# A change to a kernel

A Trainium2 kernel in Tile for eight cores. Each change is traced through the code before it is run; then its result is given, and at the end why.

## The reference

~~~python
import jax, jax.numpy as jnp
from jax import lax
import numpy as np
D_MODEL = 2048
BATCH = 1
SEQ = 512
DEPTH = 1
CHUNK = 64
Q_BLOCK = 128
SB_HEADS = 8
SB_HEAD_DIM = 128
SB_WIDTH = SB_HEADS * SB_HEAD_DIM
SA_HEADS = 8
SA_HEAD_DIM = 128
SA_WIDTH = SA_HEADS * SA_HEAD_DIM
IDX_HEADS = 16
IDX_DIM = 64
TOPK_MAX = 256
RMS_EPS = 1e-6
IN_WIDTH = 4 * SB_WIDTH + 4 * SA_WIDTH + IDX_HEADS * IDX_DIM + IDX_DIM + IDX_HEADS + 2 * D_MODEL
kernel_name = "hybrid_stickbreak_dsa_gated_block"
def _split_points():
    sizes = [SB_WIDTH] * 4 + [SA_WIDTH] * 4 + [IDX_HEADS * IDX_DIM, IDX_DIM, IDX_HEADS, D_MODEL, D_MODEL]
    return [int(c) for c in np.cumsum(sizes)[:-1]]
def rms_norm(x, g):
    xf = x.astype(jnp.float32)
    y = xf * lax.rsqrt(jnp.mean(xf * xf, axis=-1, keepdims=True) + RMS_EPS)
    return (y * g.astype(jnp.float32)).astype(x.dtype)
def alibi_slopes(n_heads):
    return jnp.exp2(-8.0 * (jnp.arange(n_heads, dtype=jnp.float32) + 1.0) / n_heads)
def stick_breaking_attention(q, k, v):
    b, s, h, dh = q.shape
    scale = dh ** -0.5
    kpos = jnp.arange(s)
    def block(i):
        start = i * Q_BLOCK
        qb = lax.dynamic_slice_in_dim(q, start, Q_BLOCK, axis=1)
        qpos = start + jnp.arange(Q_BLOCK)
        z = jnp.einsum('bqhd,bshd->bhqs', qb, k).astype(jnp.float32) * scale
        strict = kpos[None, :] < qpos[:, None]
        log_keep = jnp.where(strict, jax.nn.log_sigmoid(-z), 0.0)
        after = lax.cumsum(log_keep, axis=3, reverse=True) - log_keep
        w = jnp.where(strict, jnp.exp(jax.nn.log_sigmoid(z) + after), 0.0)
        return jnp.einsum('bhqs,bshd->bqhd', w.astype(v.dtype), v)
    out = lax.map(block, jnp.arange(s // Q_BLOCK))
    return jnp.moveaxis(out, 0, 1).reshape(b, s, h, dh)
def indexed_sparse_attention(q, k, v, q_idx, k_idx, w_idx):
    b, s, h, dh = q.shape
    n_sel = min(TOPK_MAX, s // 4)
    kpos = jnp.arange(s)
    slopes = alibi_slopes(h)
    def block(i):
        start = i * Q_BLOCK
        qpos = start + jnp.arange(Q_BLOCK)
        visible = kpos[None, :] < (qpos[:, None] // CHUNK + 1) * CHUNK
        qi = lax.dynamic_slice_in_dim(q_idx, start, Q_BLOCK, axis=1)
        wi = lax.dynamic_slice_in_dim(w_idx, start, Q_BLOCK, axis=1).astype(jnp.float32) * IDX_HEADS ** -0.5
        dots = jnp.einsum('bqhd,bsd->bqhs', qi, k_idx).astype(jnp.float32) * IDX_DIM ** -0.5
        score = jnp.einsum('bqhs,bqh->bqs', jax.nn.relu(dots), wi)
        score = jnp.where(visible[None], score, -jnp.inf)
        top_val, top_idx = lax.top_k(score, n_sel)
        valid = jnp.isfinite(top_val)
        kg = jax.vmap(lambda kk, ii: kk[ii])(k, top_idx)
        vg = jax.vmap(lambda vv, ii: vv[ii])(v, top_idx)
        qb = lax.dynamic_slice_in_dim(q, start, Q_BLOCK, axis=1)
        logits = jnp.einsum('bqhd,bqkhd->bhqk', qb, kg).astype(jnp.float32) * dh ** -0.5
        dist = jnp.abs(qpos[None, :, None] - top_idx).astype(jnp.float32)
        logits = logits - slopes[None, :, None, None] * dist[:, None]
        logits = jnp.where(valid[:, None], logits, -jnp.inf)
        p = jax.nn.softmax(logits, axis=-1)
        return jnp.einsum('bhqk,bqkhd->bqhd', p.astype(v.dtype), vg)
    out = lax.map(block, jnp.arange(s // Q_BLOCK))
    return jnp.moveaxis(out, 0, 1).reshape(b, s, h, dh)
def setup_float32(seed: int = 0) -> dict:
    key = jax.random.key(0)
    ks = jax.random.split(key, 7)
    x = jax.random.normal(ks[0], (BATCH, SEQ, D_MODEL), jnp.float32)
    norm_gain = 1.0 + 0.01 * jax.random.normal(ks[1], (DEPTH, D_MODEL), jnp.float32)
    w_in = jax.random.normal(ks[2], (DEPTH, D_MODEL, IN_WIDTH), jnp.float32) * D_MODEL ** -0.5
    w_branch_sb = jax.random.normal(ks[3], (DEPTH, SB_WIDTH, D_MODEL), jnp.float32) * SB_WIDTH ** -0.5
    w_branch_sa = jax.random.normal(ks[4], (DEPTH, SA_WIDTH, D_MODEL), jnp.float32) * SA_WIDTH ** -0.5
    w_out = jax.random.normal(ks[5], (DEPTH, D_MODEL, D_MODEL), jnp.float32) * D_MODEL ** -0.5
    final_norm_gain = 1.0 + 0.01 * jax.random.normal(ks[6], (D_MODEL,), jnp.float32)
    return {"x": x, "norm_gain": norm_gain, "w_in": w_in, "w_branch_sb": w_branch_sb,
            "w_branch_sa": w_branch_sa, "w_out": w_out, "final_norm_gain": final_norm_gain}
def reference_float32(x, norm_gain, w_in, w_branch_sb, w_branch_sa, w_out, final_norm_gain):
    b, s, _ = x.shape
    h = x
    splits = _split_points()
    for layer in range(DEPTH):
        u = rms_norm(h, norm_gain[layer])
        proj = jnp.einsum('bsd,de->bse', u, w_in[layer])
        (q_sb, k_sb, v_sb, z_sb, q_sa, k_sa, v_sa, z_sa,
         q_ix, k_ix, w_ix, g_sb, g_sa) = jnp.split(proj, splits, axis=-1)
        o_sb = stick_breaking_attention(q_sb.reshape(b, s, SB_HEADS, SB_HEAD_DIM),
                                        k_sb.reshape(b, s, SB_HEADS, SB_HEAD_DIM),
                                        v_sb.reshape(b, s, SB_HEADS, SB_HEAD_DIM))
        y_sb = jnp.einsum('bse,ed->bsd', o_sb.reshape(b, s, SB_WIDTH) * jax.nn.silu(z_sb), w_branch_sb[layer])
        o_sa = indexed_sparse_attention(q_sa.reshape(b, s, SA_HEADS, SA_HEAD_DIM),
                                        k_sa.reshape(b, s, SA_HEADS, SA_HEAD_DIM),
                                        v_sa.reshape(b, s, SA_HEADS, SA_HEAD_DIM),
                                        q_ix.reshape(b, s, IDX_HEADS, IDX_DIM), k_ix, w_ix)
        y_sa = jnp.einsum('bse,ed->bsd', o_sa.reshape(b, s, SA_WIDTH) * jax.nn.silu(z_sa), w_branch_sa[layer])
        mixed = jax.nn.sigmoid(g_sb) * y_sb + jax.nn.sigmoid(g_sa) * y_sa
        h = h + jnp.einsum('bsd,de->bse', mixed, w_out[layer])
    return rms_norm(h, final_norm_gain)
_drawn_inputs = setup_float32
def setup_float32(seed=0):
    import zlib
    import numpy as np
    out = dict(_drawn_inputs(seed))
    spreads = {}
    factors = {'norm_gain': 3.462, 'final_norm_gain': 5.574}
    for name, (base, spread) in spreads.items():
        noise = np.random.default_rng([zlib.crc32(name.encode()), seed]).standard_normal(out[name].shape)
        drawn = base * np.exp(spread * noise) if base else spread * noise
        out[name] = __import__('jax').numpy.asarray(drawn.astype(out[name].dtype))
    for name, factor in factors.items():
        out[name] = (out[name] * factor).astype(out[name].dtype)
    return out
def setup_inputs():
    return {k: jnp.asarray(v).astype(jnp.bfloat16) for k, v in setup_float32(0).items()}
def reference(**inputs):
    out = reference_float32(**{k: v.astype(jnp.float32) for k, v in inputs.items()})
    return jax.tree.map(lambda v: v.astype(jnp.bfloat16), out)
~~~

## The kernel

This version passes the check below. Parts that the changes do not touch are left out, as marked.

~~~python
import numpy as np
import concourse.bass as bass
from concourse import mybir
from concourse.masks import make_identity
BF = mybir.dt.bfloat16
F32 = mybir.dt.float32
ACT = mybir.ActivationFunctionType
ALU = mybir.AluOpType
AX = mybir.AxisListType
GROUPS = [list(range(8))]
NEG = -1.0e30
GONE = -3.0e38
GONE_T = -2.0e38
def input_shard_spec():
    cols = ("core_a", "core_b", "hbm")
    return {
        "x": (None, cols, None),
        "w_branch_sb": (None, None, cols),
        "w_branch_sa": (None, None, cols),
        "w_out": (None, None, cols),
        "final_norm_gain": (cols,),
    }
def kernel(tc, ins, outs):
    nc = tc.nc
    x, w_in, out = ins["x"][0], ins["w_in"][0], outs[0][0]
    P, S, D, KT = 128, 512, 2048, 16
    wv_all = w_in.rearrange("(k p) c -> p k c", p=P)
    pid_s = nc.sync.partition_id()
    slopes = np.exp2(-(np.arange(8, dtype=np.float32) + 1.0))
    cst_np = np.zeros((8, P, 4), np.float32)
    cst_np[:, :, 0] = slopes[:, None]
    cst_np[:, :, 1] = (64.0 * (np.arange(8) + 1.0))[:, None]
    cst_d = nc.inline_tensor(cst_np, name="percore")
    with tc.sbuf_pool(name="const", bufs=1) as cp, tc.sbuf_pool(name="act", bufs=1) as ap, \
            tc.sbuf_pool(name="wts", bufs=4) as wp, tc.sbuf_pool(name="tmp", bufs=2) as tp, \
# ... lines 36 to 45 stand in the diff
                nc.gpsimd.tensor_copy(out=t[0:1, 0, 0:1], in_=after)
# ... lines 47 to 60 stand in the diff
        order = tc.manual_schedule(engines={ET.PE, ET.Activation, ET.DVE, ET.Pool, ET.SP})
        order.__enter__()
        warm = atp.tile([P, S], F32, tag="at", name="warm")
# ... lines 64 to 94 stand in the diff
            def send_x(c):
                return cc.remote_dma_broadcast_einops(xR[:, c].rearrange("p r k f -> p r (k f)"), xov[:, c],
                                                      remote_sem=cc.sems[c], repeat="R p f -> S p R f")
            inc = [send_x(0), send_x(1)]
            identf = cp.tile([P, P], F32, name="identf")
            make_identity(nc, identf[:])
            onesf = cp.tile([P, P], F32, name="onesf")
            nc.gpsimd.memset(onesf[:], 1.0)
            epst = cp.tile([P, 16], F32, name="epst")
# ... lines 104 to 111 stand in the diff
            return xR[:, k // 4, :, k % 4, :]
        xT = cp.tile([P, KT, S], BF, tag="big_b", name="xT")
        def gain_x(k, eng):
            dst = xT[:, k, :].rearrange("p (r f) -> p r f", r=8)
            if eng == "v":
                nc.vector.tensor_scalar(out=dst, in0=xr(k), scalar1=gT[:, k:k + 1], scalar2=None, op0=ALU.mult)
            else:
                nc.scalar.activation(out=dst, in_=xr(k), func=ACT.Copy, scale=gT[:, k:k + 1])
        ssq_t = cp.tile([64, 16], F32, name="ssq")
# ... lines 121 to 151 stand in the diff
        nc.gpsimd.tensor_tensor(out=ipair[:], in0=identf[:, 0:64], in1=identf[:, 64:128], op=ALU.add)
        dist = cp.tile([P, S], F32, name="dist")
        nc.gpsimd.iota(dist[:], pattern=[[-1, S]], base=384, channel_multiplier=1,
# ... lines 155 to 164 stand in the diff
        for c in range(4):
            for k in range(4 * c, 4 * c + 4):
                for l in range(2):
                    nc.tensor.matmul(ps_qi[:], lhsT=wq2[:, l, k, :], rhs=xr(k), start=(k == 0 and l == 0),
                                     stop=(k == KT - 1 and l == 1))
            if c < 3:
                gain_x(4 * c, "a")
                gain_x(4 * c + 1, "a")
                gain_x(4 * c + 2, "v")
                gain_x(4 * c + 3, "v")
            if c == 2:
# ... lines 176 to 181 stand in the diff
                nc.tensor.matmul(pk[0:80, 0:64], lhsT=w_kw[:, k, :], rhs=xg2[:, l, k, :],
                                 start=(l == 0 and k == 0), stop=(l == 1 and k == KT - 1))
        kf = ap.tile([64, 64], F32, name="kf")
        nc.vector.tensor_tensor(out=kf[:], in0=pk[0:64, 0:64], in1=rown[0:64, :], op=ALU.mult)
        khl = ap.tile([64, 2, 64], BF, name="khl")
        nc.vector.tensor_copy(out=khl[:, 0, :], in_=kf[:])
        nc.vector.tensor_tensor(out=khl[:, 1, :], in0=kf[:], in1=khl[:, 0, :], op=ALU.subtract)
# ... lines 189 to 219 stand in the diff
            i4 = sum(cc.remote_dma_broadcast_einops(xresT[:, j], xo[:].rearrange("p (s j) f -> p j s f", s=8)[:, j],
# ... lines 221 to 226 stand in the diff
        gate_mark = qhl[0:1, 1, 0:1]
        w_qsb = load_w(0, after=gate_mark)
        w_v = cp.tile([P, KT, 2, P], BF, tag="big_c", name="w_v")
        nc.gpsimd.tensor_copy(out=w_v[0:1, 0, 0, 0:1], in_=gate_mark)
        nc.sync.dma_start(out=w_v[:, :, 0, :], in_=wv_all[:, :, bass.ds(pid_s * P + 2048, P)])
        nc.gpsimd.tensor_copy(out=w_v[0:1, 0, 1, 0:1], in_=gate_mark)
        nc.sync.dma_start(out=w_v[:, :, 1, :], in_=wv_all[:, :, bass.ds(pid_s * P + 6144, P)])
        w_zsb = load_w(3072, after=gate_mark)
        w_ksa = load_w(5120, after=gate_mark)
        w_qsa = load_w(4096)
        w_zsa = load_w(7168)
        wg = [load_w((G_SB if i < 2 else G_SA) + (i % 2) * P, stride=256) for i in range(4)]
        clock = [0.0]
        deferred = []
        def defer(us, fn):
            deferred.append((clock[0] + us, len(deferred), fn))
        def run_deferred():
            while True:
                due = sorted([d for d in deferred if d[0] <= clock[0]])
                if not due:
                    return
                deferred.remove(due[0])
                due[0][2]()
        def scaled(ps, out_ap, scale=1.0):
            raw = tp.tile([P, S], F32, tag="raw", name="raw")
            nc.scalar.activation(out=raw[:], in_=ps[:], func=ACT.Copy, scale=scale)
            nc.gpsimd.tensor_tensor(out=out_ap, in0=raw[:], in1=rbc, op=ALU.mult)
        def proj(w, name, done):
            ps = mmp.tile([P, S], F32, tag="mm", name="ps_" + name)
            for k in range(KT):
                nc.tensor.matmul(ps[:], lhsT=w[:, k, :], rhs=xT[:, k, :], start=(k == 0), stop=(k == KT - 1))
                yield 0.262
            done(ps)
        HS = 128.0 ** -0.5
        res = {}
        def qk(w, name, scale):
            t = ap.tile([P, S], BF, name=name)
            res[name] = t
            return proj(w, name, lambda ps: scaled(ps, t[:], scale))
        def zproj(w, name):
            t = ap.tile([P, S], F32, name=name)
            res[name] = t
            def done(ps):
                zt = tp.tile([P, S], F32, tag="e0", name="zt")
                scaled(ps, zt[:])
                def act():
                    th = tp.tile([P, S], F32, tag="zth", name="zth")
                    nc.scalar.activation(out=th[:], in_=zt[:], func=ACT.Tanh, scale=0.5)
                    nc.gpsimd.tensor_tensor(out=th[:], in0=th[:], in1=zt[:], op=ALU.mult)
                    nc.gpsimd.tensor_tensor(out=t[:], in0=th[:], in1=zt[:], op=ALU.add)
# ... lines 277 to 279 left out
        def gate(i):
            t = gts[i // 2][:, i % 2, :]
            def done(ps):
                nc.vector.tensor_tensor(out=t, in0=ps[:], in1=rbc, op=ALU.mult)
                defer(1.5, lambda: nc.scalar.activation(out=t, in_=t, func=ACT.Tanh, scale=0.5))
            return proj(wg[i], "g%d" % i, done)
        v = ap.tile([P, 4, 2, P], BF, name="v")
        rstd = cp.tile([P, 16], F32, name="rstd")
        def vproj():
            for tp2 in range(2):
                ps = mmp.tile([P, 2, 256], F32, tag="mm", name="ps_v")
                for tt in range(2):
                    t = tp2 * 2 + tt
                    for k in range(KT):
                        nc.tensor.matmul(ps[:, tt, :], lhsT=xT[:, k, t * P:(t + 1) * P],
                                         rhs=w_v[:, k, :, :].rearrange("p a b -> p (a b)"),
                                         start=(k == 0), stop=(k == KT - 1))
                        yield 0.131
                for tt in range(2):
                    t = tp2 * 2 + tt
                    nc.scalar.activation(out=v[:, t, :, :].rearrange("p a b -> p (a b)"), in_=ps[:, tt, :],
                                         func=ACT.Copy, scale=rstd[:, t:t + 1])
        queue = [qk(w_ksb, "k_sb", 1.0), qk(w_qsb, "q_sb", HS), vproj(), zproj(w_zsb, "z_sb"),
                 qk(w_ksa, "k_sa", 1.0), qk(w_qsa, "q_sa", HS), zproj(w_zsa, "z_sa"),
                 gate(0), gate(1), gate(2), gate(3)]
        queue_left = [len(queue)]
        def fill(us):
            end = clock[0] + us
            while clock[0] < end - 0.01:
                if not queue:
                    clock[0] = end
                    run_deferred()
                    return
                try:
                    clock[0] += next(queue[0])
                except StopIteration:
                    queue.pop(0)
                run_deferred()
        def fill_until(n):
            while len(queue) > n:
                try:
                    clock[0] += next(queue[0])
# ... lines 322 to 341 stand in the diff
            lq = qst[:, j, :, :].rearrange("p a b -> p (a b)")
            nc.tensor.matmul(dp[:], lhsT=lq, rhs=kst[:, :, 0, :], start=True, stop=False)
            nc.tensor.matmul(dp[:], lhsT=lq, rhs=kst[:, :, 1, :], start=False, stop=True)
            rl = tp.tile([P, S], F32, tag="rl", name="rl")
            nc.scalar.activation(out=rl[:], in_=dp[:], func=ACT.Relu)
            if j == 0:
                nc.vector.tensor_scalar(out=accs[:], in0=rl[:], scalar1=wsel[:, 0:1], scalar2=None, op0=ALU.mult)
# ... lines 349 to 359 stand in the diff
            m8 = tp.tile([64, 8], F32, tag="m8", name="m8")
            nc.vector.max(out=m8[:], in_=work[:])
            nc.vector.match_replace(out=work[:], in_to_replace=m8[:], in_values=work[:], imm_value=GONE)
        osb = accp.tile([P, S], F32, tag="acc", name="osb")
        wts = {}
        def pv_transpose(pt, t, eng):
            tps = tpp.tile([P, 4, P], BF, tag="tps", name="ptps")
            for kb in range(t + 1):
                nc.tensor.transpose(tps[:, kb, :], pt[:, kb * P:(kb + 1) * P], ident[:])
            pT = tp.tile([P, 4, P], BF, tag="pT", name="pT")
            if eng == "a":
                nc.scalar.copy(out=pT[:, 0:t + 1, :], in_=tps[:, 0:t + 1, :])
            else:
                nc.vector.tensor_copy(out=pT[:, 0:t + 1, :], in_=tps[:, 0:t + 1, :])
            return pT
        def pv(pT, t, b, ops):
            for kb in range(t + 1):
                nc.tensor.matmul(ops[:, t * P:(t + 1) * P], lhsT=v[:, kb, b, :], rhs=pT[:, kb, :], start=(kb == 0),
                                 stop=(kb == t))
        def sb_first(t):
            n = (t + 1) * P
            zp = atp.tile([P, S], F32, tag="at", name="zp")
            nc.tensor.matmul(zp[:, 0:n], lhsT=res["q_sb"][:, t * P:(t + 1) * P], rhs=res["k_sb"][:, 0:n], start=True,
                             stop=True)
            kp = tp.tile([P, S], F32, tag="kp", name="kp")
            nc.scalar.activation(out=kp[:, 0:n], in_=zp[:, 0:n], func=ACT.Sigmoid, scale=-1.0)
            sg = tp.tile([P, S], F32, tag="sg", name="sg")
            nc.scalar.activation(out=sg[:, 0:n], in_=zp[:, 0:n], func=ACT.Sigmoid)
            for m, other in ((kp, 1.0), (sg, 0.0)):
                nc.gpsimd.affine_select(out=m[:, n - P:n], in_=m[:, n - P:n], pattern=[[-1, P]],
                                        compare_op=ALU.is_gt, fill=other, base=0, channel_multiplier=1)
            wts[t] = (kp, sg)
        def sb_scan(t):
            n = (t + 1) * P
            kp, sg = wts[t]
            af = tp.tile([P, S], F32, tag="af", name="af")
            nc.gpsimd.memset(af[:, n - 1:n], 1.0)
            nc.vector.tensor_tensor_scan(out=af[:, 0:n - 1][:, ::-1], data0=kp[:, 1:n][:, ::-1],
                                         data1=kp[:, 1:n][:, ::-1], initial=1.0, op0=ALU.mult, op1=ALU.bypass)
            wt = tp.tile([P, S], BF, tag="wt", name="wt")
            nc.gpsimd.tensor_tensor(out=wt[:, 0:n], in0=sg[:, 0:n], in1=af[:, 0:n], op=ALU.mult)
            wts[t] = wt
        def sb_last(t):
            pT = pv_transpose(wts[t], t, "a")
            fill(0.8)
            pv(pT, t, 0, osb)
        gob = cp.tile([P, 2, 8, S], BF, tag="big_d", name="gob")
        gosb, gosa = gob[:, 0], gob[:, 1]
        def sb_send():
            go_sb = ap.tile([P, S], BF, name="go_sb")
            nc.vector.scalar_tensor_tensor(out=go_sb[:], in0=osb[:], scalar=0.25, in1=res["z_sb"][:], op0=ALU.mult,
                                           op1=ALU.mult)
            with tc.collective(replica_groups=GROUPS, shared_outs=[gosb], sems=1, stream="osb") as cc:
                i1 = cc.remote_dma_broadcast_einops(gosb, go_sb[:], remote_sem=cc.sems[0], repeat="R p f -> S p R f")
                cc.wait_inc(cc.sems[0], i1, acquire=[gosb])
        def exp_table():
# ... lines 416 to 423 stand in the diff
            for f, *args in plan.get(i, []):
                f(*args)
        msk = ap.tile([64, S], BF, name="msk")
        nc.vector.scalar_tensor_tensor(out=msk[:], in0=work[:], scalar=GONE_T, in1=nv[:], op0=ALU.is_gt, op1=ALU.max)
        mk = cp.tile([P, 9, S], BF, tag="big_e", name="mk")
        with tc.collective(replica_groups=GROUPS, shared_outs=[mk[:]], sems=1, stream="mask") as cc:
            i1 = cc.remote_dma_broadcast_einops(mk[0:64, 1:9, :], msk[:], remote_sem=cc.sems[0],
                                                repeat="R p f -> S p R f")
            i1 += cc.remote_dma_broadcast_einops(mk[64:128, 0:8, :], msk[:], remote_sem=cc.sems[0],
                                                 repeat="R p f -> S p R f")
            cc.wait_inc(cc.sems[0], i1, acquire=[mk[:]])
        sb_send()
        wb = []
        for nm in ("w_branch_sb", "w_branch_sa"):
            t = cp.tile([P, 8, 256], BF, tag="t_" + nm, name=nm)
            nc.gpsimd.tensor_copy(out=t[0:1, 0, 0:1], in_=gate_mark)
            nc.sync.dma_start(out=t[:], in_=ins[nm][0].rearrange("(k p) c -> p k c", p=P))
            wb.append(t)
        wo = cp.tile([P, KT, 256], BF, tag="big_c", name="wo")
        nc.sync.dma_start(out=wo[:], in_=ins["w_out"][0].rearrange("(k p) c -> p k c", p=P))
        fg = cp.tile([P, 256], BF, name="fg")
        nc.gpsimd.tensor_copy(out=fg[0:1, 0:1], in_=gate_mark)
        nc.sync.dma_start(out=fg[:], in_=ins["final_norm_gain"][:].partition_broadcast(P))
        fill(3.0)
        mrall = cp.tile([P, 4, 8, 2, P], BF, tag="big_a", name="mrall")
        for h in range(4):
            nc.vector.tensor_copy(out=mrall[0:1, h, 0, 0, 0:1], in_=msk[0:1, 0:1])
        osa = accp.tile([P, S], F32, tag="acc", name="osa")
        sa = {}
        def sa_logits(t):
            n = (t + 1) * P
            lp = atp.tile([P, S], F32, tag="at", name="lp")
            nc.tensor.matmul(lp[:, 0:n], lhsT=res["q_sa"][:, t * P:(t + 1) * P], rhs=res["k_sa"][:, 0:n], start=True,
                             stop=False)
            nc.tensor.matmul(lp[:, 0:n], lhsT=esel[:], rhs=mk[:, 2 * t + 1, 0:n], start=False, stop=True)
            lg = tp.tile([P, S], F32, tag="af", name="lg")
            mxt = tp.tile([P, 1], F32, tag="mxt", name="mxt")
            nc.vector.tensor_tensor_reduce(out=lg[:, 0:n], in0=lp[:, 0:n], in1=bias[:, 384 - P * t:384 - P * t + n],
                                           scale=1.0, scalar=GONE, op0=ALU.subtract, op1=ALU.max, accum_out=mxt[:])
            nmx = tp.tile([P, 1], F32, tag="nmx", name="nmx")
            nc.vector.tensor_scalar(out=nmx[:], in0=mxt[:], scalar1=-1.0, scalar2=None, op0=ALU.mult)
            pe = tp.tile([P, S], BF, tag="pe", name="pe")
            sm = tp.tile([P, 1], F32, tag="sm", name="sm")
            nc.scalar.activation(out=pe[:, 0:n], in_=lg[:, 0:n], func=ACT.Exp, bias=nmx[:], accum_out=sm[:])
            sa[t] = (pe, sm)
        def sa_norm(t):
            n = (t + 1) * P
            pe, sm = sa[t]
            rs = tp.tile([P, 1], F32, tag="rs", name="rs")
            nc.vector.reciprocal(out=rs[:], in_=sm[:])
            p2 = tp.tile([P, S], BF, tag="p2", name="p2")
            nc.vector.tensor_scalar(out=p2[:, 0:n], in0=pe[:, 0:n], scalar1=rs[:], scalar2=None, op0=ALU.mult)
# ... lines 476 to 478 left out
        fill(1.6)
# ... lines 480 to 482 left out
        pT0 = pv_transpose(sa[0], 0, "v")
        fill(0.5)
        sa_logits(3)
        pT1 = pv_transpose(sa[1], 1, "v")
        pv(pT0, 0, 1, osa)
        sa_norm(2)
        fill(1.0)
        pv(pT1, 1, 1, osa)
        pT2 = pv_transpose(sa[2], 2, "v")
        sa_norm(3)
        fill(1.0)
        pv(pT2, 2, 1, osa)
        pT3 = pv_transpose(sa[3], 3, "v")
        fill(0.8)
        pv(pT3, 3, 1, osa)
        go_sa = ap.tile([P, S], BF, name="go_sa")
        nc.vector.scalar_tensor_tensor(out=go_sa[:], in0=osa[:], scalar=0.25, in1=res["z_sa"][:], op0=ALU.mult,
                                       op1=ALU.mult)
        with tc.collective(replica_groups=GROUPS, shared_outs=[gosa], sems=1, stream="osa") as cc:
            i1 = cc.remote_dma_broadcast_einops(gosa, go_sa[:], remote_sem=cc.sems[0], repeat="R p f -> S p R f")
            cc.wait_inc(cc.sems[0], i1, acquire=[gosa])
        fill_until(0)
        fill(5.0)
        parts = {}
        def branch(b, q):
            ts = slice(q * P, (q + 1) * P)
            ps = mmp.tile([P, S], F32, tag="mm", name="ps_y")
            pv2 = ps[:, 0:256].rearrange("p (d f) -> p d f", d=2)
            for dt in range(2):
                for r in range(8):
                    nc.tensor.matmul(pv2[:, dt, :], lhsT=wb[b][:, r, dt * P:(dt + 1) * P], rhs=gob[:, b, r, ts],
                                     start=(r == 0), stop=(r == 7))
            t1 = tp.tile([P, 2, P], F32, tag="t%d" % b, name="t%d" % b, bufs=3 if b == 0 else 2)
            nc.vector.scalar_tensor_tensor(out=t1[:], in0=gts[b][:, :, ts], scalar=1.0, in1=pv2, op0=ALU.add,
                                           op1=ALU.mult)
            parts[b, q] = t1
        def mix(q):
            mx = ap.tile([P, 2, P], BF, name="mx%d" % q)
            nc.vector.tensor_tensor(out=mx[:], in0=parts[0, q][:], in1=parts[1, q][:], op=ALU.add)
            mr = mrall[:, q]
            with tc.collective(replica_groups=GROUPS, shared_outs=[mr], sems=1, stream="mx%d" % q) as cc:
                i1 = cc.remote_dma_broadcast_einops(mr.rearrange("p r a b -> p r (a b)"),
# ... lines 525 to 531 stand in the diff
            po = ps[:, 0:256]
            for k in range(KT):
                nc.tensor.matmul(po, lhsT=mr[:, k // 2, k % 2, :], rhs=wo[:, k, :], start=(k == 0),
                                 stop=(k == KT - 1))
# ... lines 536 to 545 stand in the diff
                i1 = cc.remote_dma_broadcast_einops(fr, st[:], remote_sem=cc.sems[0], repeat="R p f -> S p R f")
                cc.wait_inc(cc.sems[0], i1, acquire=[fr])
        eps8 = cp.tile([P, 16], F32, name="eps8")
        nc.gpsimd.memset(eps8[:], D * 1e-6 / 8)
        ros = {}
        def finish_stat(t):
# ... lines 552 to 568 stand in the diff
        mix(0)
        branch(1, 1)
        mix(1)
        branch(0, 2)
# ... lines 573 to 587 stand in the diff
        finish_stat(3)
        finish_scale(3)
        order.__exit__(None, None, None)
~~~

## The check

Each version is built for the chip and then run in the instruction-level simulator with its race detector on. The run must end, and the outputs must be finite and agree with the reference within bounds. A version can fail by a data race, a semaphore race, a deadlock, NaN or inf, wrong values, a read of memory that it has not written, or a refusal by the build. The simulator fills memory that was never written with NaN and refuses most reads of bytes that still belong to an earlier tile. Tile gives a tile its slot at its first write; tiles of one tag take their slots in the order in which the code first writes them, while other ready work may be reordered; a deadlock over slots is found when the kernel is built.

## Change 1, to the kernel above

~~~diff
--- before.py
+++ after.py
@@ -36,10 +36,12 @@
             tc.psum_pool(name="mm", bufs=3) as mmp, tc.psum_pool(name="tps", bufs=2) as tpp, \
             tc.psum_pool(name="at", bufs=2) as atp, tc.psum_pool(name="acc", bufs=1) as accp:
         G_SB, G_SA = 9296, 11344
+        xown = tp.tile([64, D], BF, tag="big4", name="xown")
+        nc.sync.dma_start(out=xown[:], in_=x[:, :])
         gnat = cp.tile([KT, P], BF, name="gnat")
         nc.sync.dma_start(out=gnat[:], in_=ins["norm_gain"][0].rearrange("(k p) -> k p", p=P))
-        xown = tp.tile([64, D], BF, tag="big4", name="xown")
-        nc.sync.dma_start(out=xown[:], in_=x[:, :])
+        w_kw = cp.tile([P, KT, 80], BF, name="w_kw")
+        nc.sync.dma_start(out=w_kw[:], in_=wv_all[:, :, 9216:9296])
         def load_w(col0, stride=P, after=None):
             t = wp.tile([P, KT, P], BF, tag="w", name="w_in")
             if after is not None:
@@ -47,14 +49,11 @@
             nc.sync.dma_start(out=t[:], in_=wv_all[:, :, bass.ds(pid_s * stride + col0, P)])
             return t
         w_qi = wp.tile([P, KT, P], BF, tag="w", name="w_qi")
-        def load_qi(hh, after=None):
-            if after is not None:
-                nc.gpsimd.tensor_copy(out=w_qi[0:1, hh * 8, 0:1], in_=after)
-            nc.sync.dma_start(out=w_qi[:, hh * 8:(hh + 1) * 8, :],
-                              in_=wv_all[:, hh * 8:(hh + 1) * 8, bass.ds(pid_s * P + 8192, P)])
+        def load_qi(k0, k1):
+            nc.sync.dma_start(out=w_qi[:, k0:k1, :], in_=wv_all[:, k0:k1, bass.ds(pid_s * P + 8192, P)])
         cst = cp.tile([P, 16], F32, name="cst")
         nc.sync.dma_start(out=cst[:, 0:4], in_=cst_d[bass.ds(pid_s, 1), :, :].rearrange("o p f -> (o p) f"))
-        load_qi(0)
+        load_qi(0, 4)
         ident = cp.tile([P, P], BF, name="ident")
         make_identity(nc, ident[:])
         ET = mybir.EngineType
@@ -64,31 +63,33 @@
         def warmup(n):
             for _ in range(n):
                 nc.tensor.matmul(warm[:, 0:P], lhsT=ident[:], rhs=ident[:], start=True, stop=True)
-        warmup(4)
-        gps = tpp.tile([P, 8, P], BF, tag="tps", name="gps")
+        warmup(10)
+        xo = cp.tile([P, KT, 64], BF, name="xo")
+        xops = [tpp.tile([P, 8, P], BF, tag="tps", name="xops") for _ in range(2)]
+        def x_transposes(k0, k1):
+            for k in range(k0, k1):
+                nc.tensor.transpose(xops[k // 8][:, k % 8, 0:64], xown[:, k * P:(k + 1) * P], ident[0:64, 0:64])
+        x_transposes(0, 8)
+        nc.scalar.copy(out=xo[:, 0:4, :], in_=xops[0][:, 0:4, 0:64])
+        nc.scalar.copy(out=w_qi[0:1, 4, 0:1], in_=xo[0:1, 0, 0:1])
+        load_qi(4, 8)
+        nc.scalar.copy(out=xo[:, 4:8, :], in_=xops[0][:, 4:8, 0:64])
+        nc.scalar.copy(out=w_qi[0:1, 8, 0:1], in_=xo[0:1, 4, 0:1])
+        load_qi(8, 16)
+        gps = accp.tile([P, 8, P], BF, tag="acc", name="gps")
         nc.tensor.transpose(gps[:, 0, 0:KT], gnat[:], ident[0:KT, 0:KT])
         gT = cp.tile([P, KT], F32, name="gT")
         nc.vector.tensor_copy(out=gT[:], in_=gps[:, 0, 0:KT])
-        warmup(6)
-        xo = cp.tile([P, KT, 64], BF, name="xo")
-        for g in range(2):
-            ps = tpp.tile([P, 8, P], BF, tag="tps", name="xops")
-            for kk in range(8):
-                nc.tensor.transpose(ps[:, kk, 0:64], xown[:, (g * 8 + kk) * P:(g * 8 + kk + 1) * P], ident[0:64, 0:64])
-            if g == 0:
-                nc.scalar.copy(out=xo[:, 0:8, :], in_=ps[:, :, 0:64])
-                nc.scalar.copy(out=w_qi[0:1, 8, 0:1], in_=xo[0:1, 0, 0:1])
-                load_qi(1)
+        x_transposes(8, 16)
         wq2 = cp.tile([P, 2, KT, P], BF, tag="big_e", name="wq2")
         def fold_wq(c):
             for k in range(4 * c, 4 * c + 4):
                 nc.vector.tensor_scalar(out=wq2[:, 0, k, :], in0=w_qi[:, k, :], scalar1=gT[:, k:k + 1], scalar2=None,
                                         op0=ALU.mult)
-            for k in range(4 * c, 4 * c + 4):
                 nc.vector.scalar_tensor_tensor(out=wq2[:, 1, k, :], in0=w_qi[:, k, :], scalar=gT[:, k:k + 1],
                                                in1=wq2[:, 0, k, :], op0=ALU.mult, op1=ALU.subtract)
         fold_wq(0)
-        nc.vector.tensor_copy(out=xo[:, 8:16, :], in_=ps[:, :, 0:64])
+        nc.vector.tensor_copy(out=xo[:, 8:16, :], in_=xops[1][:, :, 0:64])
         xR = cp.tile([P, 4, 8, 4, 64], BF, tag="big_d", name="xR")
         xov = xo[:].rearrange("p (c k) f -> p c (k f)", c=4)
         with tc.collective(replica_groups=GROUPS, shared_outs=[xR[:]], sems=4, stream="x") as cc:
@@ -104,8 +105,8 @@
             nc.gpsimd.memset(epst[:], -0.5)
             xgf = cp.tile([P, KT, 64], F32, tag="t_w_branch_sb", name="xgf")
             xg2 = cp.tile([P, 2, KT, 64], BF, name="xg2")
+            inc += [send_x(2), send_x(3)]
             nc.gpsimd.tensor_tensor(out=xgf[:], in0=xo[:], in1=gT[:].unsqueeze(2).to_broadcast([P, KT, 64]), op=ALU.mult)
-            inc += [send_x(2), send_x(3)]
             for c in range(4):
                 cc.wait_inc(cc.sems[c], inc[c], acquire=[xR[:, c]])
         def xr(k):
@@ -121,31 +122,24 @@
         ssq = ssq_t[:, 0:1]
         sq = tp.tile([64, D], BF, tag="big4", name="sq")
         nc.scalar.activation(out=sq[:], in_=xown[:], func=ACT.Square, accum_out=ssq)
-        nc.gpsimd.tensor_copy(out=xg2[:, 0], in_=xgf[:])
-        nc.gpsimd.tensor_tensor(out=xg2[:, 1], in0=xgf[:], in1=xg2[:, 0], op=ALU.subtract)
         ms_t = cp.tile([64, 16], F32, name="ms")
         ms = ms_t[:, 0:1]
         rso_t = cp.tile([64, 16], F32, name="rso")
         rso = rso_t[:, 0:1]
         dg = cp.tile([64, 64], F32, name="dg")
-        for c in range(4):
-            if c > 0:
-                fold_wq(c)
-            if c == 0:
-                x_mark = wq2[0:1, 1, 0, 0:1]
-                w_kw = cp.tile([P, KT, 80], BF, name="w_kw")
-                nc.vector.tensor_copy(out=w_kw[0:1, 0, 0:1], in_=x_mark)
-                nc.sync.dma_start(out=w_kw[:], in_=wv_all[:, :, 9216:9296])
-                w_ksb = wp.tile([P, KT, P], BF, tag="w", name="w_in")
-                nc.vector.tensor_copy(out=w_ksb[0:1, 0, 0:1], in_=x_mark)
-                nc.sync.dma_start(out=w_ksb[:], in_=wv_all[:, :, bass.ds(pid_s * P + 1024, P)])
-            if c == 1:
-                nc.vector.tensor_scalar(out=ms, in0=ssq, scalar1=1.0 / D, scalar2=1e-6, op0=ALU.mult,
-                                        op1=ALU.add)
-                nc.gpsimd.tensor_tensor(out=rso, in0=ms, in1=epst[0:64, 0:1], op=ALU.pow)
-                kst = ap.tile([P, 8, 2, 64], BF, name="kst")
-                nc.gpsimd.memset(kst[64:128, :, 1, :], 0.0)
+        nc.vector.tensor_scalar(out=ms, in0=ssq, scalar1=1.0 / D, scalar2=1e-6, op0=ALU.mult, op1=ALU.add)
+        nc.gpsimd.tensor_copy(out=xg2[:, 0], in_=xgf[:])
+        nc.gpsimd.tensor_tensor(out=rso, in0=ms, in1=epst[0:64, 0:1], op=ALU.pow)
+        nc.gpsimd.tensor_tensor(out=xg2[:, 1], in0=xgf[:], in1=xg2[:, 0], op=ALU.subtract)
+        kst = ap.tile([P, 8, 2, 64], BF, name="kst")
+        nc.gpsimd.memset(kst[64:128, :, 1, :], 0.0)
+        fold_wq(1)
+        w_ksb = wp.tile([P, KT, P], BF, tag="w", name="w_in")
+        nc.vector.tensor_copy(out=w_ksb[0:1, 0, 0:1], in_=wq2[0:1, 1, 7, 0:1])
+        nc.sync.dma_start(out=w_ksb[:], in_=wv_all[:, :, bass.ds(pid_s * P + 1024, P)])
+        fold_wq(2)
         nc.vector.tensor_scalar(out=dg[:], in0=identf[0:64, 0:64], scalar1=rso, scalar2=None, op0=ALU.mult)
+        fold_wq(3)
         esel = cp.tile([P, P], BF, name="esel")
         nc.gpsimd.tensor_scalar(out=esel[:], in0=ident[:], scalar1=NEG, scalar2=None, op0=ALU.mult)
         ipair = cp.tile([P, 64], F32, name="ipair")
@@ -155,10 +149,6 @@
                        allow_small_or_imprecise_dtypes=True)
         kio = cp.tile([64, S], F32, name="kio")
         nc.gpsimd.iota(kio[:], pattern=[[1, S]], base=0, channel_multiplier=0, allow_small_or_imprecise_dtypes=True)
-        nv = cp.tile([64, S], F32, name="nv")
-        nc.gpsimd.tensor_scalar(out=nv[:], in0=kio[:], scalar1=cst[0:64, 1:2], scalar2=None, op0=ALU.is_ge)
-        mneg = cp.tile([64, S], F32, name="mneg")
-        nc.gpsimd.tensor_scalar(out=mneg[:], in0=nv[:], scalar1=NEG, scalar2=None, op0=ALU.mult)
         rown = cp.tile([P, 64], F32, name="rown")
         warmup(24)
         ps_qi = mmp.tile([P, S], F32, tag="mm", name="ps_qi")
@@ -176,6 +166,12 @@
                 rps = atp.tile([P, S], F32, tag="at", name="rps")
                 nc.tensor.matmul(rps[:, 0:64], lhsT=onesf[0:64, :], rhs=dg[:], start=True, stop=True)
                 nc.vector.tensor_copy(out=rown[:], in_=rps[:, 0:64])
+            if c == 3:
+                for k in range(12, 16):
+                    gain_x(k, "v")
+        qhl = ap.tile([P, 2, S], BF, name="qhl")
+        nc.scalar.copy(out=qhl[:, 0, :], in_=ps_qi[:])
+        nc.vector.tensor_tensor(out=qhl[:, 1, :], in0=ps_qi[:], in1=qhl[:, 0, :], op=ALU.subtract)
         pk = atp.tile([P, S], F32, tag="at", name="pk")
         for l in range(2):
             for k in range(KT):
@@ -189,31 +185,24 @@
         wT = ap.tile([P, 2, 64], F32, name="wT")
         for d in range(2):
             nc.vector.tensor_copy(out=wT[64:80, d, :], in_=pk[64:80, 0:64])
-        gain_x(12, "v")
-        gain_x(13, "v")
-        qhl = ap.tile([P, 2, S], BF, name="qhl")
-        nc.scalar.copy(out=qhl[:, 0, :], in_=ps_qi[:])
-        nc.vector.tensor_tensor(out=qhl[:, 1, :], in0=ps_qi[:], in1=qhl[:, 0, :], op=ALU.subtract)
-        gain_x(14, "v")
-        gain_x(15, "v")
         rbc4 = cp.tile([P, 8, 64], F32, name="rbc4")
         rbc = rbc4[:].rearrange("p r f -> p (r f)")
         qst = ap.tile([P, 8, 2, 64], BF, name="qst")
         xresT = cp.tile([P, 2, 8, 64], BF, name="xresT")
         with tc.collective(replica_groups=GROUPS, shared_outs=[qst[:], kst[:], rbc4[:], xresT[:]], sems=4,
                            stream="idx") as cc:
-            i1 = cc.remote_dma_broadcast_einops(kst[0:64], khl[:], remote_sem=cc.sems[0],
-                                                repeat="R p l f -> S p R l f")
-            i1 += cc.remote_dma_broadcast_einops(kst[64:128, :, 0, :], khl[:, 0, :], remote_sem=cc.sems[0],
-                                                 repeat="R p f -> S p R f")
+            i3 = cc.remote_dma_broadcast_einops(rbc4[:], rown[:], remote_sem=cc.sems[2], repeat="R p f -> S p R f")
             i2 = 0
-            for h in range(2):
-                for l in range(2):
+            for l in range(2):
+                for h in range(2):
                     i2 += cc.remote_dma_broadcast_einops(
                         qst[l * 64:(l + 1) * 64, :, h, :],
                         qhl[h * 64:(h + 1) * 64, l, :].rearrange("p (s f) -> p s f", s=8),
                         remote_sem=cc.sems[1], rearrange="R p S f -> S p R f")
-            i3 = cc.remote_dma_broadcast_einops(rbc4[:], rown[:], remote_sem=cc.sems[2], repeat="R p f -> S p R f")
+            i1 = cc.remote_dma_broadcast_einops(kst[64:128, :, 0, :], khl[:, 0, :], remote_sem=cc.sems[0],
+                                                repeat="R p f -> S p R f")
+            i1 += cc.remote_dma_broadcast_einops(kst[0:64], khl[:], remote_sem=cc.sems[0],
+                                                 repeat="R p l f -> S p R l f")
             cc.wait_inc(cc.sems[0], i1, acquire=[kst[:]])
             cc.wait_inc(cc.sems[1], i2, acquire=[qst[:]])
             cc.wait_inc(cc.sems[2], i3, acquire=[rbc4[:]])
@@ -221,6 +210,10 @@
                                                     remote_sem=cc.sems[3], rearrange="R p S f -> S p R f")
                      for j in range(2))
             cc.wait_inc(cc.sems[3], i4, acquire=[xresT[:]])
+        nv = cp.tile([64, S], F32, name="nv")
+        nc.gpsimd.tensor_scalar(out=nv[:], in0=kio[:], scalar1=cst[0:64, 1:2], scalar2=None, op0=ALU.is_ge)
+        mneg = cp.tile([64, S], F32, name="mneg")
+        nc.gpsimd.tensor_scalar(out=mneg[:], in0=nv[:], scalar1=NEG, scalar2=None, op0=ALU.mult)
         order.__exit__(None, None, None)
         order = tc.manual_schedule(engines={ET.PE, ET.Activation, ET.DVE})
         order.__enter__()
@@ -322,20 +315,15 @@
                 except StopIteration:
                     queue.pop(0)
                 run_deferred()
+        fill(2.6)
         wtp = atp.tile([P, S], F32, tag="at", name="wtp")
         nc.tensor.transpose(wtp[:, 0:16], wT[64:80, :, :].rearrange("p a b -> p (a b)"), identf[64:80, 64:80])
         wsel = ap.tile([P, 8], F32, name="wsel")
         wtv = wtp[:, 0:16].rearrange("p (j h) -> p j h", h=2)
         nc.vector.tensor_copy(out=wsel[0:64, :], in_=wtv[0:64, :, 0])
         nc.vector.tensor_copy(out=wsel[64:128, :], in_=wtv[64:128, :, 1])
-        fill_until(10)
         bias = cp.tile([P, S], F32, name="bias")
         nc.scalar.activation(out=bias[:], in_=dist[:], func=ACT.Abs, scale=cst[:, 0:1])
-        rtp = atp.tile([P, S], F32, tag="at", name="rtp")
-        for t in range(4):
-            nc.tensor.matmul(rtp[:, t:t + 1], lhsT=rbc[0:1, t * P:(t + 1) * P], rhs=onesf[0:1, 0:1], start=True,
-                             stop=True)
-        nc.scalar.copy(out=rstd[:, 0:4], in_=rtp[:, 0:4])
         accs = ap.tile([P, S], F32, name="accs")
         for j in range(8):
             dp = atp.tile([P, S], F32, tag="at", name="dp")
@@ -349,11 +337,14 @@
             else:
                 nc.vector.scalar_tensor_tensor(out=accs[:], in0=rl[:], scalar=wsel[:, j:j + 1], in1=accs[:],
                                                op0=ALU.mult, op1=ALU.add)
-            if j >= 2:
-                fill(0.3)
+            fill(0.3)
         fill(0.8)
         sps = accp.tile([64, S], F32, tag="acc", name="sps")
         nc.tensor.matmul(sps[:], lhsT=ipair[:], rhs=accs[:], start=True, stop=True)
+        for t in range(4):
+            rsc = tp.tile([P, P], F32, tag="rsc", name="rsc")
+            nc.vector.tensor_tensor_reduce(out=rsc[:], in0=rbc[:, t * P:(t + 1) * P], in1=identf[:], scale=1.0,
+                                           scalar=0.0, op0=ALU.mult, op1=ALU.add, accum_out=rstd[:, t:t + 1])
         work = ap.tile([64, S], F32, name="work")
         nc.vector.tensor_tensor(out=work[:], in0=sps[:], in1=mneg[:], op=ALU.add)
         def topk_round():
@@ -416,8 +407,8 @@
             dummy = tp.tile([1, 16], F32, tag="dummy", name="dummy")
             nc.scalar.activation(out=dummy[:], in_=epst[0:1, :], func=ACT.Exp)
         plan = {4: [(sb_first, 0)], 5: [(sb_first, 1)], 6: [(sb_scan, 0), (sb_scan, 1), (sb_first, 2)],
-                7: [(sb_last, 0)], 8: [(sb_scan, 2), (sb_first, 3), (exp_table,), (sb_last, 1)], 10: [(sb_scan, 3), (sb_last, 2)],
-                13: [(sb_last, 3)]}
+                7: [(sb_last, 0)], 8: [(sb_scan, 2), (sb_first, 3), (sb_last, 1)], 10: [(sb_scan, 3), (sb_last, 2)],
+                13: [(sb_last, 3)], 15: [(exp_table,)]}
         for i in range(16):
             topk_round()
             fill(1.5)
@@ -525,7 +516,8 @@
                                                     mx[:].rearrange("p a b -> p (a b)"), remote_sem=cc.sems[0],
                                                     repeat="R p f -> S p R f")
                 cc.wait_inc(cc.sems[0], i1, acquire=[mr])
-        frall = cp.tile([P, 4, 8, 129], F32, tag="big_b", name="frall")
+        frall = cp.tile([P, 4, 8, 258], BF, tag="big_b", name="frall")
+        outs_t = {}
         def out_tile(t):
             mr = mrall[:, t]
             ps = mmp.tile([P, S], F32, tag="mm", name="ps_o")
@@ -536,10 +528,13 @@
                 if k in (4, 5):
                     nc.tensor.matmul(ps[:, (k - 4) * P:(k - 3) * P], lhsT=xresT[:, k - 4, 2 * t:2 * t + 2, :].rearrange("p r f -> p (r f)"),
                                      rhs=ident[:], start=False, stop=False)
-            st = ap.tile([P, 129], F32, name="st%d" % t)
+            st = ap.tile([P, 258], BF, name="st%d" % t)
+            outs_t[t] = (po, st)
+        def out_evac(t):
+            po, st = outs_t[t]
             sqo = tp.tile([P, 256], BF, tag="sqo", name="sqo")
-            nc.scalar.activation(out=sqo[:], in_=po, func=ACT.Square, accum_out=st[:, 128:129])
-            nc.vector.scalar_tensor_tensor(out=st[:].bitcast(BF)[:, 0:256], in0=po, scalar=D ** 0.5, in1=fg[:],
+            nc.scalar.activation(out=sqo[:], in_=po, func=ACT.Square, accum_out=st[:, 256:258].bitcast(F32))
+            nc.vector.scalar_tensor_tensor(out=st[:, 0:256], in0=po, scalar=D ** 0.5, in1=fg[:],
                                            op0=ALU.mult, op1=ALU.mult)
             fr = frall[:, t]
             with tc.collective(replica_groups=GROUPS, shared_outs=[fr], sems=1, stream="f%d" % t) as cc:
@@ -552,17 +547,20 @@
             fr = frall[:, t]
             so = tp.tile([P, 1], F32, tag="so", name="so")
             s8 = tp.tile([P, 8], F32, tag="s8", name="s8")
-            nc.vector.tensor_tensor_reduce(out=s8[:], in0=fr[:, :, 128], in1=eps8[:, 0:8], scale=1.0, scalar=0.0,
+            nc.vector.tensor_tensor_reduce(out=s8[:], in0=fr[:, :, 256:258].bitcast(F32)[:, :, 0], in1=eps8[:, 0:8], scale=1.0, scalar=0.0,
                                            op0=ALU.add, op1=ALU.add, accum_out=so[:])
             ros[t] = tp.tile([P, 1], F32, tag="ro", name="ro")
             nc.gpsimd.tensor_tensor(out=ros[t][:], in0=so[:], in1=epst[:, 0:1], op=ALU.pow)
         def finish_scale(t):
             ro = ros[t]
             ot = wp.tile([P, 8, 256], BF, tag="w", name="ot")
-            frb = frall[:, t].bitcast(BF)
-            nc.vector.tensor_scalar(out=ot[:, 0:5], in0=frb[:, 0:5, 0:256], scalar1=ro[:], scalar2=None, op0=ALU.mult)
-            nc.scalar.activation(out=ot[:, 5:8], in_=frb[:, 5:8, 0:256], func=ACT.Copy, scale=ro[:])
-            nc.sync.dma_start(out=out[t * P:(t + 1) * P, :], in_=ot[:].rearrange("p a b -> p (a b)"))
+            frb = frall[:, t]
+            for lo, mid, hi in (((0, 5, 8),) if t < 3 else ((0, 3, 4), (4, 6, 8))):
+                nc.vector.tensor_scalar(out=ot[:, lo:mid], in0=frb[:, lo:mid, 0:256], scalar1=ro[:], scalar2=None,
+                                        op0=ALU.mult)
+                nc.scalar.activation(out=ot[:, mid:hi], in_=frb[:, mid:hi, 0:256], func=ACT.Copy, scale=ro[:])
+                nc.sync.dma_start(out=out[t * P:(t + 1) * P, lo * 256:hi * 256],
+                                  in_=ot[:, lo:hi].rearrange("p a b -> p (a b)"))
         branch(0, 0)
         branch(0, 1)
         branch(1, 0)
@@ -573,15 +571,19 @@
         branch(1, 2)
         mix(2)
         out_tile(0)
+        out_evac(0)
         branch(0, 3)
         branch(1, 3)
         mix(3)
         out_tile(1)
         finish_stat(0)
+        out_evac(1)
         finish_scale(0)
         out_tile(2)
+        out_evac(2)
         finish_stat(1)
         out_tile(3)
+        out_evac(3)
         finish_scale(1)
         finish_stat(2)
         finish_scale(2)
~~~

### Trace

1. The hunks, in order.
 - Head: `xown` loads first, `w_kw` loads here ungated, and `load_qi` takes a k range.
 - Warm-up: `xops` becomes two `tps` tiles, `gps` moves to `acc`, and `xo` is copied in pieces with marks in `w_qi[0:1, 4]` and `[0:1, 8]`.
 - `fold_wq` interleaves hi and lo. `send_x(2)` and `send_x(3)` move ahead of `xgf`.
 - `ms`, `rso`, `xg2`, `kst`, folds 1 to 3, `w_ksb` and `dg` are reordered; `nv` and `mneg` move later.
 - Gains 12..15 move into c == 3, and `qhl` goes before `pk`.
 - The idx sends are reordered over the same `sems[0..2]`.
 - `fill_until(10)` becomes `fill(2.6)`. The `rtp` matmuls become four reduces into `rstd` through a new tag `rsc`.
 - `exp_table` moves to round 15.
 - `frall` and `st` become BF 258 wide, `out_evac` is split off, and the last output is stored in two halves.

2. PSUM at the start. The pools take 3 + 2 + 2 + 1 = 8 banks. Does the earlier `xops` pair starve another tile? Tag `tps` has two slots; `xops[0]` is first written at k = 0 and `xops[1]` at k = 8. `gps` takes the only `acc` slot and its last reader is the `gT` copy. `sps` asks for that slot much later. PE order is `xops[0]`, `gps`, `xops[1]`, with no wait on a later instruction. No cycle forms.

3. The weights of the index query. ACT copies `xo[:, 0:4]`, marks `w_qi[0:1, 4]`, and `load_qi(4, 8)` overwrites that mark; the same follows for 8..15. The first DMA covers k = 0..3, so the marks touch other bytes, and the tracked write-after-write orders each mark with its own DMA. `fold_wq(1)` reads 4..7 and folds 2 and 3 read 8..15, all loaded. `xo[:, 8:16]` is written by DVE before any send in program order. `w_kw` is whole and loaded before `pk` reads it.

4. Engine order around `rso`. DVE `ms` needs ACT's `Square`, which needs only `xown`. Pool computes `rso` after `ms`, and DVE `dg` follows `fold_wq(2)`. Pool's `xg2` needs `xgf`, whose inputs `xo` and `gT` come earlier. No engine waits on its own later instruction. The mark for `w_ksb` reads `wq2[.., 1, 7]`, written by `fold_wq(1)` two lines before.

5. Main loop. At c = 3 DVE runs gains 12..15 after `xR[:, 3]` arrives; gains 0..11 remain at c = 0..2. `qhl` reads `ps_qi` after its last matmul, and its DVE subtract reads ACT's high half, so the two readers of that bank are ordered. All of `xT` is written before `proj` reads it.

6. The idx collective. `i1` still sums two sends on `sems[0]`, `i2` four on `sems[1]`, and `i3` one on `sems[2]`; each wait names its own sum. The q loops swap l and h but keep both indices in place. The `kst` memset still comes before the collective. `nv` and `mneg` are written before `work` and `msk` read them.

7. Projection timing. Could a tile now be read before its generator wrote it? `fill(2.6)` runs 10 matmuls; eight `fill(0.3)` run two each, making 26; `fill(0.8)` runs four, making 30. So `k_sb` finishes its 16 and `q_sb` stands at 14. In round 0 `q_sb` takes two more and is evacuated, then `vproj` takes eight of 64 steps; later rounds give 12. The first half of `v` is evacuated in round 3 and the rest by round 5 or 6. `sb_first(0)` reads q and k at round 4, `sb_last(0)` reads v at round 7. Both come later. `z_sb` takes about 4.2 us after roughly 9 us of 24, before `sb_send`; the delay against the old schedule is two matmuls. `k_sb` held open in its own `mm` bank is not disturbed by `dp` in `at`.

8. `rstd`. The reduce multiplies `rbc[:, t*P:(t+1)*P]` by `identf`, so partition p sums to `rbc[p, t*128+p]`, the factor of token t*128+p. This equals what the transposing matmul gave. It is written after `sps` is issued, and `vproj` first reads it in round 3 by step 7. `rbc` has arrived by `sems[2]`. Tag `rsc` adds 2 x 512 B = 1 KiB; the total cannot be formed from the printed lines.

9. `st` and `frall`. 258 x 2 = 516 B equals 129 x 4, so `big_b` does not grow. The sum lands at byte 512 of each row; rows step 516 B, a multiple of 4, so the fp32 view `[:, :, 256:258].bitcast(F32)` is aligned with step 129 words. `st[:, 0:256]` and 256:258 are written by DVE and ACT before the send, covering all 516 B.

10. The sum now travels as two bf16 elements. Could its low half look like NaN? Exponent bits all ones in the low 16 bits are possible, at about one in 256. A copy between equal dtypes moves bits, and the only arithmetic reader uses the fp32 view; output columns use 0:256 only. Whether a finiteness check applies to the copied bf16 view is not shown, and the Trainium skill does not say.

11. Tail. Each `out_evac(t)` follows its `out_tile(t)` before the next tile is made, so at most one `po` waits among three `mm` slots. ACT and DVE both read that bank; the Trainium skill's PSUM page says that two engines on one bank and quadrant collide even on reads, and the tile dependency tracking serializes same-bank pairs. For t = 3 the ranges 0:3, 3:4, 4:6 and 6:8 cover all eight blocks, and columns 0:1024 and 1024:2048 match.

12. `exp_table` at round 15 only reads `epst` into a dummy; the values of later activations do not depend on its place.

13. Weighing: no ordering or index fault is found. The riskiest new access is the fp32 statistic carried inside a bf16 tile, closed on values by the matching `bitcast(F32)` on both sides; a check on the intermediate bf16 view is the remaining doubt. The forecast is a pass.

Verdict before the run: it passes the check (chance of passing: 68 in 100).

### Result

The version produced NaN or inf.

~~~text
concourse.bass_interp.WorkerFailure: Worker process crashed during simulation: 4 (exit code 1)
Worker 4 raised bass_rust.NonfiniteError: st0_1220 has 1 nan elements, 0.0030281007751937986%
~~~

## Trying a fix

Step 10 found this and left it as a doubt. `st0` has 128 x 258 = 33024 elements, and one is the quoted 0.003028%: a low half of the fp32 sum, judged as bf16. A repair can use an fp32 carrier, whose exponents come from whole sums or finite high halves.

~~~diff
--- before.py
+++ after.py
@@ -517,5 +517,5 @@
                                                     repeat="R p f -> S p R f")
                 cc.wait_inc(cc.sems[0], i1, acquire=[mr])
-        frall = cp.tile([P, 4, 8, 258], BF, tag="big_b", name="frall")
+        frall = cp.tile([P, 4, 8, 129], F32, tag="big_b", name="frall")
         outs_t = {}
         def out_tile(t):
@@ -529,11 +529,11 @@
                     nc.tensor.matmul(ps[:, (k - 4) * P:(k - 3) * P], lhsT=xresT[:, k - 4, 2 * t:2 * t + 2, :].rearrange("p r f -> p (r f)"),
                                      rhs=ident[:], start=False, stop=False)
-            st = ap.tile([P, 258], BF, name="st%d" % t)
+            st = ap.tile([P, 129], F32, name="st%d" % t)
             outs_t[t] = (po, st)
         def out_evac(t):
             po, st = outs_t[t]
             sqo = tp.tile([P, 256], BF, tag="sqo", name="sqo")
-            nc.scalar.activation(out=sqo[:], in_=po, func=ACT.Square, accum_out=st[:, 256:258].bitcast(F32))
-            nc.vector.scalar_tensor_tensor(out=st[:, 0:256], in0=po, scalar=D ** 0.5, in1=fg[:],
+            nc.scalar.activation(out=sqo[:], in_=po, func=ACT.Square, accum_out=st[:, 128:129])
+            nc.vector.scalar_tensor_tensor(out=st[:].bitcast(BF)[:, 0:256], in0=po, scalar=D ** 0.5, in1=fg[:],
                                            op0=ALU.mult, op1=ALU.mult)
             fr = frall[:, t]
@@ -548,5 +548,5 @@
             so = tp.tile([P, 1], F32, tag="so", name="so")
             s8 = tp.tile([P, 8], F32, tag="s8", name="s8")
-            nc.vector.tensor_tensor_reduce(out=s8[:], in0=fr[:, :, 256:258].bitcast(F32)[:, :, 0], in1=eps8[:, 0:8], scale=1.0, scalar=0.0,
+            nc.vector.tensor_tensor_reduce(out=s8[:], in0=fr[:, :, 128], in1=eps8[:, 0:8], scale=1.0, scalar=0.0,
                                            op0=ALU.add, op1=ALU.add, accum_out=so[:])
             ros[t] = tp.tile([P, 1], F32, tag="ro", name="ro")
@@ -555,5 +555,5 @@
             ro = ros[t]
             ot = wp.tile([P, 8, 256], BF, tag="w", name="ot")
-            frb = frall[:, t]
+            frb = frall[:, t].bitcast(BF)
             for lo, mid, hi in (((0, 5, 8),) if t < 3 else ((0, 3, 4), (4, 6, 8))):
                 nc.vector.tensor_scalar(out=ot[:, lo:mid], in0=frb[:, lo:mid, 0:256], scalar1=ro[:], scalar2=None,
~~~

Each fp32 word of `st` is now either a whole sum of squares or two finite bf16 outputs, the second supplying the exponent, so neither reads as NaN. Rows stay 516 B, so space is unchanged, and the views are those of the passing kernel. `out_evac` and the split last store remain. The stop came at `st0`, so a fault in the later tail could still show; the traced order there looks sound. Chance of passing: 90 in 100.

The patched version passed the check.

The run confirms that no tile in the simulated program is judged non-finite any more and that the rest of the change passes with it; nothing was run on a chip. The bytes sent and the arithmetic are the same as before, so the patch only quiets the check. It gives up the bf16 declarations of `st` and `frall`, and keeps `out_evac` and the split last store. No run tested the `frall` edit alone.

## Why change 1 failed

The deciding rule is that finiteness is judged on operands that an instruction or a DMA reads, the send's source among them, in the dtype of the view through which they are read, on the way and not only in outputs; the send reads `st[:]` without a bitcast, so here as bf16. Before the change both tiles were F32, so the sum was one whole word, and a word of two bf16 outputs is NaN or inf only if its upper half is. `frall` receives the same bytes, so the patch gives it the same declaration; the message names only `st0`, and the printed reads of the bf16 `frall` take the sum through `bitcast(F32)` and only columns 0:256 as bf16, so none of them would have been refused for a low half.

On a chip the bytes of the sum would be moved and read back as fp32, so only the checker objects.

The trace in hindsight. Step 10 found the place and then let it go. It asked whether the low half could "look like NaN" and gave "about one in 256". It then set aside whether a finiteness check covers the bf16 view as "not shown".

Two things printed before the run spoke against that. The check asks for finite outputs and also lists "NaN or inf" among the ways a version fails, without limiting it to the outputs. The code being replaced also kept `st` and `frall` as F32 and reached the data through `st[:].bitcast(BF)[:, 0:256]`, a view in which no low half of the sum stands alone. The patched version returns to that layout and passes.

The odds were not multiplied out. There are 128 sums in a tile, four tiles and eight cores, so 4096 sums. A low half is a NaN when its eight exponent bits are all ones and its seven mantissa bits are not all zero, which is 254 of 65536 patterns. If low bits are about uniform, some sixteen NaN patterns are expected, and on that assumption the failure was close to certain.

Step 13 then called the risk closed on values by the matching `bitcast(F32)`, which is true of the arithmetic. It named the check on the bf16 view as the remaining doubt, which was the right doubt, and still forecast a pass without testing the low half in bf16, the dtype in which the send reads `st[:]`. The byte counts in step 9 hold on recounting.

To carry over. When a change packs an fp32 value into bytes that an instruction or a DMA reads through a bf16 view, test the low half as a bf16 number and multiply the odds by the number of values stored, since this simulator judges finiteness by the dtype of the view through which an operand is read.
